# Query and key head packing in `proj_qk`: one full-height high/low split per pair of heads, with the key blocks assembled by DMA

A Trainium2 kernel in Tile, reviewed for correctness before it was run.

## The reference

~~~python
import jax, jax.numpy as jnp
from jax import lax
import numpy as np
D_MODEL = 1024
BATCH = 1
SEQ = 512
DEPTH = 2
CHUNK = 64
LEFT_CHUNKS = 8
BAND = (LEFT_CHUNKS + 1) * CHUNK
HEAD_DIM = 64
N_HEADS_A = 8
N_HEADS_C = 8
WIDTH_A = N_HEADS_A * HEAD_DIM
WIDTH_C = N_HEADS_C * HEAD_DIM
POOL_WINDOWS = (2, 4, 8, 16)
N_POOL_GROUPS = 4
POOL_GROUP_DIM = 128
WIDTH_B = N_POOL_GROUPS * POOL_GROUP_DIM
REL_CLIP = 128
N_REL = 2 * REL_CLIP + 1
N_BRANCHES = 3
D_FF = 2816
Q_BLOCK = 128
N_MOD = 9
EPS = 1e-6
NEG_INF = -1e30
SPLIT_SIZES = (WIDTH_A, WIDTH_A, WIDTH_A, WIDTH_B, WIDTH_C, WIDTH_C, WIDTH_C, N_HEADS_C, N_BRANCHES * D_MODEL)
D_IN = sum(SPLIT_SIZES)
SPLIT_POINTS = tuple(int(p) for p in np.cumsum(SPLIT_SIZES)[:-1])
kernel_name = "hybrid_chunk_causal_encoder"
def rms_norm(x, gain):
    xf = x.astype(jnp.float32)
    y = xf * lax.rsqrt(jnp.mean(xf * xf, axis=-1, keepdims=True) + EPS)
    return (y * gain.astype(jnp.float32)).astype(x.dtype)
def modulate(h, shift, scale):
    return h * (1 + scale[:, None, :]) + shift[:, None, :]
def swiglu(h, w_gate, w_up, w_down):
    return (jax.nn.silu(h @ w_gate) * (h @ w_up)) @ w_down
def chunked_relpos_attention(q, k, v, gq, gk, rel_bias):
    B, S, H, dh = q.shape
    nc = S // CHUNK
    qf = rms_norm(q, gq).astype(jnp.float32) * (dh ** -0.5)
    kf = rms_norm(k, gk).astype(jnp.float32)
    qc = qf.reshape(B, nc, CHUNK, H, dh)
    pad = ((0, 0), (LEFT_CHUNKS * CHUNK, 0), (0, 0), (0, 0))
    kp = jnp.pad(kf, pad).reshape(B, nc + LEFT_CHUNKS, CHUNK, H, dh)
    vp = jnp.pad(v, pad).reshape(B, nc + LEFT_CHUNKS, CHUNK, H, dh)
    band_idx = np.arange(nc)[:, None] + np.arange(LEFT_CHUNKS + 1)[None, :]
    kb = kp[:, band_idx].reshape(B, nc, BAND, H, dh)
    vb = vp[:, band_idx].reshape(B, nc, BAND, H, dh)
    logits = jnp.einsum('bnqhd,bnkhd->bhnqk', qc, kb)
    rel = np.arange(CHUNK)[:, None] + LEFT_CHUNKS * CHUNK - np.arange(BAND)[None, :]
    rel_idx = np.clip(rel, -REL_CLIP, REL_CLIP) + REL_CLIP
    bias = rel_bias[:, rel_idx].astype(jnp.float32)
    valid = np.repeat(band_idx >= LEFT_CHUNKS, CHUNK, axis=1)
    logits = jnp.where(valid[None, None, :, None, :], logits + bias[None, :, None], NEG_INF)
    p = jax.nn.softmax(logits, axis=-1).astype(v.dtype)
    out = jnp.einsum('bhnqk,bnkhd->bnqhd', p, vb)
    return out.reshape(B, S, H * dh)
def multiscale_pool(u, w_pool, pool_scale):
    B, S, _ = u.shape
    uf = u.astype(jnp.float32)
    cs = jnp.concatenate([jnp.zeros((B, 1, WIDTH_B), jnp.float32), jnp.cumsum(uf, axis=1)], axis=1)
    t = jnp.arange(S, dtype=jnp.float32)
    diffs = []
    for g, w in enumerate(POOL_WINDOWS):
        sl = slice(g * POOL_GROUP_DIM, (g + 1) * POOL_GROUP_DIM)
        csg = cs[:, :, sl]
        upper = csg[:, 1:]
        lower = jnp.pad(csg[:, :S + 1 - w], ((0, 0), (w - 1, 0), (0, 0)))
        count = jnp.minimum(t + 1, float(w))[None, :, None]
        diffs.append((upper - lower) / count - uf[:, :, sl])
    d = jnp.stack(diffs, axis=2).astype(u.dtype)
    y = jnp.einsum('bsgc,gce->bsge', d, w_pool).reshape(B, S, WIDTH_B)
    return y * pool_scale
def forgetting_attention(q, k, v, gq, gk, f_logit):
    B, S, H, dh = q.shape
    qf = rms_norm(q, gq).astype(jnp.float32) * (dh ** -0.5)
    kf = rms_norm(k, gk).astype(jnp.float32)
    cum_logf = jnp.cumsum(jax.nn.log_sigmoid(f_logit.astype(jnp.float32)), axis=1)
    cum_k = cum_logf.transpose(0, 2, 1)
    kpos = jnp.arange(S)
    def block(i):
        start = i * Q_BLOCK
        qb = lax.dynamic_slice_in_dim(qf, start, Q_BLOCK, axis=1)
        cq = lax.dynamic_slice_in_dim(cum_k, start, Q_BLOCK, axis=2)
        logits = jnp.einsum('bqhd,bkhd->bhqk', qb, kf) + (cq[..., None] - cum_k[:, :, None, :])
        qpos = start + jnp.arange(Q_BLOCK)
        mask = kpos[None, :] <= qpos[:, None]
        logits = jnp.where(mask[None, None], logits, NEG_INF)
        p = jax.nn.softmax(logits, axis=-1).astype(v.dtype)
        return jnp.einsum('bhqk,bkhd->bqhd', p, v)
    out = lax.map(block, jnp.arange(S // Q_BLOCK))
    return out.transpose(1, 0, 2, 3, 4).reshape(B, S, H * dh)
def hybrid_mixer(h, w_in, qk_gain, rel_bias, forget_bias, w_pool, pool_scale, w_branch, w_out):
    B, S, _ = h.shape
    proj = h @ w_in
    qa, ka, va, ub, qc, kc, vc, f_lin, g_lin = jnp.split(proj, SPLIT_POINTS, axis=-1)
    ha = lambda t: t.reshape(B, S, N_HEADS_A, HEAD_DIM)
    hc = lambda t: t.reshape(B, S, N_HEADS_C, HEAD_DIM)
    ya = chunked_relpos_attention(ha(qa), ha(ka), ha(va), qk_gain[0], qk_gain[1], rel_bias)
    yb = multiscale_pool(ub, w_pool, pool_scale)
    yc = forgetting_attention(hc(qc), hc(kc), hc(vc), qk_gain[2], qk_gain[3], f_lin + forget_bias)
    ys = jnp.stack([ya, yb, yc], axis=2)
    branch = jnp.einsum('bsnw,nwd->bsnd', ys, w_branch)
    gates = jax.nn.sigmoid(g_lin.reshape(B, S, N_BRANCHES, D_MODEL))
    merged = jnp.sum(gates * branch, axis=2)
    return merged @ w_out
def setup_inputs(seed: int = 0) -> dict:
    key = jax.random.key(seed)
    ks = jax.random.split(key, 18)
    nrm = lambda k, shape, s: jax.random.normal(k, shape, jnp.float32) * s
    return {
        "x": nrm(ks[0], (BATCH, SEQ, D_MODEL), 1.0),
        "c": nrm(ks[1], (BATCH, D_MODEL), 1.0),
        "w_ada": nrm(ks[2], (DEPTH, D_MODEL, N_MOD * D_MODEL), 0.5 * D_MODEL ** -0.5),
        "b_ada": nrm(ks[3], (DEPTH, N_MOD * D_MODEL), 0.02),
        "norm_gain": 1.0 + nrm(ks[4], (DEPTH, 3, D_MODEL), 0.05),
        "ffn_w_gate": nrm(ks[5], (DEPTH, 2, D_MODEL, D_FF), D_MODEL ** -0.5),
        "ffn_w_up": nrm(ks[6], (DEPTH, 2, D_MODEL, D_FF), D_MODEL ** -0.5),
        "ffn_w_down": nrm(ks[7], (DEPTH, 2, D_FF, D_MODEL), D_FF ** -0.5),
        "w_in": nrm(ks[8], (DEPTH, D_MODEL, D_IN), D_MODEL ** -0.5),
        "qk_gain": 1.0 + nrm(ks[9], (DEPTH, 4, HEAD_DIM), 0.05),
        "rel_bias": nrm(ks[10], (DEPTH, N_HEADS_A, N_REL), 0.5),
        "forget_bias": 1.0 + 3.0 * jax.random.uniform(ks[11], (DEPTH, N_HEADS_C), jnp.float32),
        "w_pool": nrm(ks[12], (DEPTH, N_POOL_GROUPS, POOL_GROUP_DIM, POOL_GROUP_DIM), POOL_GROUP_DIM ** -0.5),
        "pool_scale": 1.0 + nrm(ks[13], (DEPTH, WIDTH_B), 0.05),
        "w_branch": nrm(ks[14], (DEPTH, N_BRANCHES, WIDTH_A, D_MODEL), WIDTH_A ** -0.5),
        "w_out": nrm(ks[15], (DEPTH, D_MODEL, D_MODEL), D_MODEL ** -0.5),
    }
def reference(x, c, w_ada, b_ada, norm_gain, ffn_w_gate, ffn_w_up, ffn_w_down, w_in, qk_gain,
              rel_bias, forget_bias, w_pool, pool_scale, w_branch, w_out):
    B = x.shape[0]
    c_act = jax.nn.silu(c)
    for l in range(DEPTH):
        mod = (c_act @ w_ada[l] + b_ada[l]).reshape(B, N_MOD, D_MODEL)
        h = modulate(rms_norm(x, norm_gain[l, 0]), mod[:, 0], mod[:, 1])
        x = x + 0.5 * mod[:, 2][:, None, :] * swiglu(h, ffn_w_gate[l, 0], ffn_w_up[l, 0], ffn_w_down[l, 0])
        h = modulate(rms_norm(x, norm_gain[l, 1]), mod[:, 3], mod[:, 4])
        x = x + mod[:, 5][:, None, :] * hybrid_mixer(h, w_in[l], qk_gain[l], rel_bias[l], forget_bias[l],
                                                      w_pool[l], pool_scale[l], w_branch[l], w_out[l])
        h = modulate(rms_norm(x, norm_gain[l, 2]), mod[:, 6], mod[:, 7])
        x = x + 0.5 * mod[:, 8][:, None, :] * swiglu(h, ffn_w_gate[l, 1], ffn_w_up[l, 1], ffn_w_down[l, 1])
    return x
_drawn_inputs = setup_inputs
def setup_inputs(seed=0):
    import zlib
    import numpy as np
    out = dict(_drawn_inputs(seed))
    spreads = {}
    factors = {'norm_gain': 2.765, 'qk_gain': 8.0, 'rel_bias': 4.331, 'pool_scale': 5.154}
    for name, (base, spread) in spreads.items():
        noise = np.random.default_rng([zlib.crc32(name.encode()), seed]).standard_normal(out[name].shape)
        drawn = base * np.exp(spread * noise) if base else spread * noise
        out[name] = __import__('jax').numpy.asarray(drawn.astype(out[name].dtype))
    for name, factor in factors.items():
        out[name] = (out[name] * factor).astype(out[name].dtype)
    return out
~~~

## The kernel before

This version passed the check below.

Parts that the change does not touch are left out, as marked.

~~~python
import contextlib
import numpy as np
import concourse.bass as bass
import concourse.tile as tile
from concourse import mybir
from concourse.masks import make_identity
F32 = mybir.dt.float32
F32R = mybir.dt.float32r
I32 = mybir.dt.int32
AF = mybir.ActivationFunctionType
ALU = mybir.AluOpType
AX = mybir.AxisListType
P = 128
T = 512
D = 1024
KD = D // P
FF = 2816
KF = FF // P
L = 2
H = 8
HD = 64
NT = T // P
EPS = 1e-6
NEG = -1e30
BIG = 3.0e38
WINDOWS = (2, 4, 8, 16)
FVOFF = (0, 128, 384, 768)
FVLEN = 1280
def encoder_kernel(tc, xT, c, w_ada, b_ada, gains, w_gate, w_up, w_down, w_qkv, w_f, w_ubg,
# ... lines 30 to 32 left out
    def open_pool(**kw):
        p = tc.tile_pool(**kw)
# ... lines 35 to 42 left out
    NB, NRAW = 17, 2
# ... lines 44 to 46 left out
    def st(shape, dt, tag, bufs):
        return sb.tile(shape, dt, tag=tag, bufs=bufs, name=nm(tag))
    WIDE, ENTRY, NARROW = 0, 8, 16
# ... lines 50 to 66 left out
    def acc(shape=(P, T)):
        return ps.tile(list(shape), F32, tag="acc", bufs=4, name=nm("acc"))
    def mmt(shape=(P, T)):
        return ps.tile(list(shape), F32, tag="mm", bufs=4, name=nm("mm"))
# ... lines 71 to 117 left out
    ident = cp.tile([P, P], F32, name="ident")
    make_identity(nc, ident)
    ones = cp.tile([P, P], F32, name="ones")
    nc.vector.memset(ones, 1.0)
    silc = [st([P, D], F32, "b", NB)]
    sil_dram = dr.tile([1, D], F32, name="sil_dram")
# ... lines 124 to 142 left out
    badac = cp.tile([P, L, 9, KD], F32, name="badac")
    nc.sync.dma_start(badac, b_ada)
    gainc = cp.tile([P, L, 3, KD], F32, name="gainc")
    nc.sync.dma_start(gainc, gains)
    qkgc = cp.tile([P, L, 4], F32, name="qkgc")
    psc = cp.tile([P, L, 4], F32, name="psc")
    fbc = cp.tile([H, L], F32, name="fbc")
    icnt = cp.tile([P, 4, 16], F32, name="icnt")
    qg8 = cp.tile([P, L, 4], F32, name="qg8")
# ... lines 152 to 156 left out
    hhi = cp.tile([P, KD, T], F32R, name="hhi")
    hlo = cp.tile([P, KD, T], F32R, name="hlo")
    x_dram = dr.tile([4, P, 2 * T], F32, name="x_dram")
    fv_dram = [dr.tile([H, FVLEN], F32, name=f"fv_dram{l}") for l in range(L)]
# ... lines 161 to 187 left out
    KINDS = (0, 1, 2, 3, 4, 5, 7, 6, 8)
# ... lines 189 to 210 left out
    MOD_RATE = [1.0]
# ... lines 212 to 222 left out
    def side_work(side=True):
# ... lines 224 to 230 left out
        elif side and in_ffn[0] and mod_tag[0] != "raw":
            mod_credit[0] += MOD_RATE[0]
            while mod_credit[0] >= 1.0:
                mod_credit[0] -= 1.0
                mod_pop()
    def wchunk(src, shape, side=True, spare=None, lo_eng=None, place=WIDE):
        lo_eng = lo_eng or nc.vector
        if not rear[0]:
# ... lines 239 to 273 left out
    HALF = T // 2
    class Norm:
# ... lines 276 to 317 left out
        def back_start(self, hs, bank):
# ... lines 319 to 326 left out
            def piece(d):
# ... lines 328 to 330 left out
                hi = hhi[:, d, cols]
                a_ins = nc.scalar.activation(hi, t, AF.Identity, bias=b)
                v_ins = nc.vector.scalar_tensor_tensor(hlo[:, d, cols], t, b, hi.bitcast(F32),
                                                       op0=ALU.add, op1=ALU.subtract)
                gate["scalar"], gate["vector"] = a_ins.ins, v_ins.ins
                last["norm"] = v_ins.ins
            self.pieces[hs] = [lambda d=d: piece(d) for d in range(KD)]
            for d in range(KD):
                later(STEP * d, lambda d=d: self.pieces[hs].pop(0)() if len(self.pieces[hs]) == KD - d else None)
    def split_to(hi, lo, src):
        nc.scalar.copy(hi, src)
        nc.vector.tensor_tensor(lo, src, hi.bitcast(F32), op=ALU.subtract)
    def k_outer(chunk_src, nch, lhs_rhs, before_last=None):
        if before_last is None:
            parts, nheld = [(None, slice(0, T), [acc() for _ in range(4)])], 2
        else:
            parts = [(hs, slice(hs * HALF, (hs + 1) * HALF), [b((P, HALF)) for _ in range(4)])
                     for hs, b in enumerate((mmt, acc))]
            nheld = 3
        def go(part, j, chunks):
# ... lines 351 to 357 left out
        for c in range(nch):
# ... lines 359 to 368 left out
            else:
                held.append((c, hi, lo))
        if before_last is not None:
            quiet[0] = 5
# ... lines 373 to 380 left out
    def residual_tail(d, hs, acc_j, gate, nxt):
        cols = slice(0, T) if hs is None else slice(hs * HALF, (hs + 1) * HALF)
        x = xd(d)[:, cols]
        nc.vector.scalar_tensor_tensor(x, acc_j, gate, x, op0=ALU.mult, op1=ALU.add)
        if nxt is not None:
            nxt.norm.sq(d, hs)
# ... lines 387 to 391 left out
    STEP = 3
    T_FIRST, T_STEP = 40, 16
    T_FIRST1, T_STEP1 = 8, 7
    FIRST, SECOND = slice(0, HALF), slice(HALF, T)
    def minus(o, a, b):
        nc.vector.tensor_tensor(o, a, b, op=ALU.subtract)
    class Blocks:
        def __init__(self, xa=None, bias=None):
# ... lines 400 to 410 left out
        def h(self, q):
            if self.xa is None:
                self.full[q] = blk("v2", F32)
                k = slice(2 * q, 2 * q + 2)
                with after("norm"):
                    nc.vector.tensor_tensor(self.full[q], hhi[:, k, :].bitcast(F32), hlo[:, k, :].bitcast(F32),
                                            op=ALU.add)
            else:
                self.full[q] = self.xa[q]
                for a in range(2):
                    t = self.full[q][:, a, :]
                    nc.scalar.activation(t, t, AF.Identity, bias=self.bias[:, 2 * q + a:2 * q + a + 1])
        def t1_t3(self, m):
            b1, b2 = self.full[m], self.full[m + 2]
# ... lines 425 to 440 left out
    class Seven:
        def __init__(self, srcs, place, vtag="v2", stag="pta"):
            top, low = srcs
            self.place, self.stag = place, stag
            self.u = st([P, 2, 4, P], F32, "raw", NRAW)
            self.v = st([P, 2, 4, P], F32, vtag, {"v2": 4, "b": NB}[vtag])
            for tile_, parts in ((self.u, (low[:, :4], top[:, :4])), (self.v, (low[:, 4:], top[:, 4:]))):
                side_work()
                for i, part in enumerate(parts):
                    last["dma"] = nc.sync.dma_start(tile_[:, i], part).ins
        def put(self, name, pair, src):
            setattr(self, name, pair)
            act_(lambda: nc.scalar.copy(pair[0], src))
            vec_(lambda: nc.vector.tensor_tensor(pair[1], src, pair[0].bitcast(F32), op=ALU.subtract))
        def s1(self):
            vec_(lambda: nc.vector.tensor_tensor(self.u[:, 0], self.u[:, 0], self.v[:, 0], op=ALU.add))
        def a11(self):
            self.put("a", duo((4, P), "w", self.place), self.u[:, 1])
        def s234(self):
            vec_(lambda: nc.vector.tensor_tensor(self.u[:, 1], self.u[:, 0], self.u[:, 1], op=ALU.subtract))
            self.s34 = st([P, 2, 4, P], F32, self.stag, {"v2": 4, "pta": 1}[self.stag])
            s2 = self.u[:, 1].unsqueeze(1).to_broadcast([P, 2, 4, P])
            vec_(lambda: nc.vector.tensor_tensor(self.s34, self.v, s2, op=ALU.subtract))
        def pair12(self):
            self.put("p12", duo((2, 4, P), "ptb"), self.u)
        def second(self):
            self.put("b", duo((2, 4, P), "w", self.place), self.v)
        def pair34(self):
            self.put("p34", duo((2, 4, P), "ptb"), self.s34)
        def prepare(self, *last):
            for step in (self.s1, self.a11, self.s234, self.pair12) + (last or (self.second, self.pair34)):
                step()
        def left(self, name):
# ... lines 474 to 488 left out
    def stretch(pairs, blocks, acts):
# ... lines 490 to 493 left out
        tens = lambda o, a, b, op: vec_(lambda: nc.vector.tensor_tensor(o, a, b, op=op))
        snap = lambda o, src: act_(lambda: nc.scalar.copy(o, src))
        def use(up, half, part, silu, product):
            cols = slice(half * HALF, (half + 1) * HALF)
            if up:
                tens(product[:, cols], part, silu[:, cols], ALU.mult)
            else:
                act_(lambda: nc.scalar.activation(silu[:, cols], part, AF.Silu))
        def high(pr):
            a = blk("b")
            acts.append(a)
            snap(a[:, 0, :], pr)
            return a, pr
        def low(a, pr):
            tens(a[:, 1, :], pr, a[:, 0, :].bitcast(F32), ALU.subtract)
        before = None
        for n in range(len(srcs)):
# ... lines 511 to 513 left out
            if n + 2 < len(srcs):
                todo.append(Seven(srcs[n + 2], NARROW))
            x, y, w = [(mmt if up else acc)((P, HALF)) for _ in range(3)]
            c = st([P, 3, HALF], F32, "v2", 4)
            if not up:
                silu = [t1(T), t1(T)]
# ... lines 520 to 531 left out
            if split:
                split.append(high(before[2][1]))
                for pair in split:
                    low(*pair)
# ... lines 536 to 546 left out
            if nxt:
                nxt.second()
            go(x, "S3", "T3", False)
            snap(c[:, 1], x)
# ... lines 551 to 563 left out
    def apply(parts, func, **kw):
        o = t1(T)
        n = T // len(parts)
        for i, p in enumerate(parts):
            nc.scalar.activation(o[:, i * n:(i + 1) * n], p, func, **kw)
        return o
    class Ffn:
# ... lines 571 to 585 left out
        def act(self, n, pg, pu, sg=None):
# ... lines 587 to 590 left out
            m = T // len(parts)
            for i, p in enumerate(parts):
                cols = slice(i * m, (i + 1) * m)
                nc.vector.tensor_tensor(pr[:, cols], p, sg[:, cols], op=ALU.mult)
            a = blk("b")
            split_to(a[:, 0, :], a[:, 1, :], pr)
            return a
        def run(self, nxt):
            l, s, ms = self.l, self.s, self.ms
            in_ffn[0] = True
            mod_tag[0] = "v2"
            parts = ((0, 6), (6, 8), (14, 8))
            for part, (f0, nf) in enumerate(parts):
                rear[0] = False
                acts = []
# ... lines 606 to 610 left out
                elif part == 0:
# ... lines 612 to 623 left out
                    u1 = self.gate_up(1, 1)
                    acts.append(self.act(0, pg, pu))
                    pu1 = mmt()
                    self.unit(pu1, u1)
                    acts.append(self.act(1, pg1, pu1))
                    n = 2
                    blocks = Blocks(self.norm.xa, modc[:, l, 3 * ms])
# ... lines 631 to 635 left out
                while n < direct:
# ... lines 637 to 642 left out
                    self.unit(pu, u)
                    acts.append(self.act(n, pg, pu))
                    n += 1
                if not opening:
# ... lines 647 to 651 left out
                for c0 in (0, T):
                    def src(c):
                        r0 = (f0 + 2 * c) * P
                        return w_down[l, s, r0:r0 + 2 * P, c0:c0 + T].rearrange("(k p) c -> p k c", p=P)
# ... lines 656 to 659 left out
                    if last and c0 == 0 and nxt is not None:
                        nxt.prefetch("v2")
                        mod_tag[0], MOD_RATE[0] = "b", 2.0
                    split = last and c0 > 0
                    hook = None
                    if split:
                        hook = nxt.prefetch_weights if nxt is not None else (lambda: None)
                    for j, hs, o in k_outer(src, nf // 2, ops, hook):
                        d = c0 // P + j
                        mod_need(l, 3 * ms + 2, c0 // P + 4)
# ... lines 670 to 673 left out
        def start(self):
# ... lines 675 to 683 left out
            for t in range(NT):
                mm(pv[:, t:t + 1], ssum[:, t * P:(t + 1) * P], ones[:, 0:1], start=True, stop=True)
            rows, chunks, tbs = {}, {}, {}
            def load(d):
                for j in range(2):
                    rows[j, d] = st([P, D], F32, "v2", 4)
                    nc.sync.dma_start(rows[j, d], w_ada[l, j, d])
                raw = st([P, 6, P], F32, "raw", NRAW)
                last["dma"] = nc.sync.dma_start(raw, w_first[d]).ins
                chunks[d] = raw, *duo((6, P))
            def dot(j, d):
                raw = rows.pop((j, d))
                m = modc[:, l, j, d:d + 1]
                vec_(lambda: nc.vector.tensor_tensor_reduce(out=raw, in0=raw, in1=silc[0], scale=1.0,
                                                            scalar=badac[:, l, j, d:d + 1], op0=ALU.mult,
                                                            op1=ALU.add, accum_out=m))
                if j == 1:
                    g = gainc[:, l, 0, d:d + 1]
                    act_(lambda: nc.scalar.activation(apre[:, l, 0, d:d + 1], m, AF.Identity, scale=g, bias=g))
            def cast(d):
                raw, hi, _ = chunks[d]
                act_(lambda: nc.scalar.copy(hi, raw))
            def rest(d, eng):
                raw, hi, lo = chunks[d]
                return eng.tensor_tensor(lo, raw, hi.bitcast(F32), op=ALU.subtract)
            def low(d):
                tb = tbs.pop(d)
                return vec_(lambda: nc.vector.tensor_tensor(hlo[:, d, :], tb, hhi[:, d, :].bitcast(F32),
                                                            op=ALU.subtract))
            load(0)
            dot(0, 0)
            cast(0)
            v = st([P, NT], F32, "nt_v4", 1)
            with tc.issue_after(order["vec"]):
                nc.vector.tensor_scalar(v, pv, 1.0 / D, EPS, op0=ALU.mult, op1=ALU.add)
            r = rsqrt(v, NT)
            dg = st([P, NT, P], F32, "ssum", 1)
            for t in range(NT):
                if t % 2:
                    act_(lambda: nc.scalar.activation(dg[:, t, :], ident, AF.Copy, scale=r[:, t:t + 1]))
                else:
                    vec_(lambda: nc.vector.tensor_scalar(dg[:, t, :], ident, r[:, t:t + 1], None, op0=ALU.mult))
            rb = mmt()
            mm(rb, ones, dg.rearrange("p a b -> p (a b)"), start=True, stop=True)
# ... lines 728 to 742 left out
            for d in range(KD):
                if d:
                    load(d)
                    cast(d)
                    rest(d, nc.gpsimd)
                    dot(0, d)
                dot(1, d)
                if d == 0:
                    vec_(lambda: rest(0, nc.vector))
                t = t1(T)
                vec_(lambda: nc.vector.tensor_tensor(t, rb, xd(d), op=ALU.mult))
                if d:
                    low(d - 1)
                a, b = apre[:, l, 0, d:d + 1], modc[:, l, 0, d:d + 1]
                act_(lambda: nc.scalar.activation(hhi[:, d, :], t, AF.Identity, scale=a, bias=b))
                tbs[d] = mmt()
                act_(lambda: nc.scalar.activation(tbs[d], t, AF.Identity, scale=a, bias=b))
                high_products(d)
                if d:
# ... lines 762 to 772 left out
    def proj(l, col, evac, pre=None, norm=None):
# ... lines 774 to 808 left out
        for t in range(NT):
            if col == 2 and t == NT - 1:
                ahead.append(qkv_chunk(l, 3, 0))
            for c, hi, lo in held:
                for kk in range(2):
                    three(t, 2 * c + kk, hi[:, kk, :], lo[:, kk, :])
                    yield
            evac(t, accs[t])
    def triple2(o, lh, ll, rh, rl, start, stop):
        triple(o, lh, ll, rh, rl, start, stop)
    def proj_v(l, col, tag, res):
        vt = [None] * NT
        def evac(t, a):
            b = st([P, H, 2, HD], F32R, tag, 4)
            a3 = a.rearrange("p (h d) -> p h d", h=H)
            for odd in range(2):
                hi, lo = b[:, odd::2, odd, :], b[:, odd::2, 1 - odd, :]
                last["values cast"] = nc.scalar.copy(hi, a3[:, odd::2, :]).ins
                last["values"] = nc.vector.tensor_tensor(lo, a3[:, odd::2, :], hi.bitcast(F32), op=ALU.subtract).ins
            vt[t] = b
        yield from proj(l, col, evac)
        res.extend(vt)
    def proj_qk(l, col, gcol, is_q, res, pre=None, norm=None):
        qs = []
        def evac(t, a):
            if t == 0:
                qs.extend((st([P, NT, T], F32, "ptb", 2), st([P, NT, H], F32, "qss", 1)))
            qn, ss = qs
            nc.scalar.copy(qn[:, t, :], a)
            sq = t2(T)
            nc.scalar.activation(sq, qn[:, t, :], AF.Square)
            nc.vector.tensor_reduce(ss[:, t, :], sq.rearrange("p (h d) -> p h d", h=H), axis=AX.X, op=ALU.add)
        yield from proj(l, col, evac, pre, norm)
        qn, ss = qs
        norm_of = {}
        def first():
            v = st([P, NT * H], F32, "nt_v32", 2)
            nc.vector.tensor_scalar(v, ss.rearrange("p t h -> p (t h)"), 1.0 / HD, EPS, op0=ALU.mult, op1=ALU.add)
            norm_of["steps"] = rsqrt_steps(v, NT * H)
            next(norm_of["steps"])
        def step():
            norm_of["r"] = next(norm_of["steps"])
        def scale(t):
            q3 = qn[:, t, :].rearrange("p (h d) -> p h d", h=H)
            r = norm_of["r"][:, t * H:(t + 1) * H].unsqueeze(2).to_broadcast([P, H, HD])
            nc.vector.tensor_tensor(q3, q3, r, op=ALU.mult)
        def turn(p):
            pt = mmt()
            for t in range(NT):
                nc.tensor.transpose(pt[:, t * P:(t + 1) * P], qn[:, t, p * P:(p + 1) * P], ident)
            pe[0] += 2.2
            b = blk("b")
            first, second = slice(0, HD), slice(HD, P)
            if is_q:
                even = blk("b")
                nc.scalar.activation(b[:, 0, :], pt, AF.Identity, scale=gcol)
                nc.vector.scalar_tensor_tensor(b[:, 1, :], pt, gcol, b[:, 0, :].bitcast(F32),
                                               op0=ALU.mult, op1=ALU.subtract)
                for o, rows, own in ((even, first, first), (even, second, first), (b, first, second)):
                    nc.gpsimd.dma_start(o[rows].bitcast(F32), b[own].bitcast(F32))
                res.append((even, b))
                return
            for odd, (own, other) in enumerate(((first, second), (second, first))):
                dst = b[:, odd, :]
                gc = gcol[own, :]
                nc.scalar.activation(dst[own, :], pt[own, :], AF.Identity, scale=gc)
                nc.vector.scalar_tensor_tensor(dst[other, :], pt[own, :], gc, dst[own, :].bitcast(F32),
                                               op0=ALU.mult, op1=ALU.subtract)
            res.append(b)
        todo = [first, step, step, step] + [lambda t=t: scale(t) for t in range(NT)]
        todo += [lambda p=p: turn(p) for p in range(4)]
        turns.append(todo)
        for n in range(8):
            later(PACE * n, lambda n=n: todo.pop(0)() if len(todo) == 12 - n else None)
        def ready(p):
            if len(todo) >= 4 - p:
                if heads[0] < (Q_GATE if is_q else K_GATE)[p]:
                    later(8, lambda: ready(p))
                else:
                    while len(todo) >= 4 - p:
                        todo.pop(0)()
        for p in range(4):
            later(TURN + (12 if col == 1 else 0) + 12 * p, lambda p=p: ready(p))
    turns = []
    heads = [2 * H]
    TURN = 52
    PACE = 5
    Q_GATE, K_GATE = (2, 3, 4, 5), (6, 7, 8, 9)
    def finish_turns(upto=3):
        for todo in turns:
            while len(todo) >= 4 - upto:
                todo.pop(0)()
    def forget(l):
        raw = st([P, KD, H], F32, "yl", 1)
        nc.sync.dma_start(raw, w_f[l])
        f2 = st([P, KD, 40], F32R, "ssum", 1)
        nc.gpsimd.memset(f2.bitcast(F32), 0.0)
        split_to(f2[:, :, :H], f2[:, :, 32:32 + H], raw)
        pf = mmt()
        for k in range(KD):
            poll()
            mm(pf[:40, :], f2[:, k, :], hhi[:, k, :], start=(k == 0), stop=False)
            mm(pf[:40, :], f2[:, k, :], hlo[:, k, :], start=False, stop=(k == KD - 1))
            pe[0] += 2.0
        z = t1(T)[:H, :]
        nc.scalar.copy(z, pf[32:32 + H, :])
        nc.vector.scalar_tensor_tensor(z, pf[:H, :], fbc[:, l:l + 1], z, op0=ALU.add, op1=ALU.add)
        a = t2(T)[:H, :]
        nc.vector.scalar_tensor_tensor(a, z, -1.0, z, op0=ALU.mult, op1=ALU.min)
        nc.scalar.activation(a, a, AF.Exp)
        nc.vector.tensor_scalar(a, a, 1.0, None, op0=ALU.add)
        nc.scalar.activation(a, a, AF.Ln)
        nc.vector.scalar_tensor_tensor(z, z, 0.0, a, op0=ALU.min, op1=ALU.subtract)
        cum = t2(T)[:H, :]
        nc.vector.tensor_tensor_scan(cum, z, z, 0.0, op0=ALU.add, op1=ALU.bypass)
        fv = st([H, 768], F32, "strip", 2)
        fz = st([H, T], F32, "ssum", 1)
        for i in range(NT):
            n = (i + 1) * P
            o = fv[:, FVOFF[i]:FVOFF[i] + n] if i < 3 else fz
            nc.vector.tensor_scalar(o, cum[:, :n], -1.0, cum[:, i * P:i * P + 1], op0=ALU.mult, op1=ALU.add)
        nc.sync.dma_start(fv_dram[l][:, :768], fv)
        nc.sync.dma_start(fv_dram[l][:, 768:], fz)
        yield
    def causal(dg):
        nc.gpsimd.affine_select(dg, dg, pattern=[[-1, P]], base=0, channel_multiplier=1,
                                compare_op=ALU.is_ge, fill=NEG)
    def strip_a(l, h):
        s = st([P, 768], F32, "strip", 2)
        nc.sync.dma_start(s[:, :T], rel[l, h])
        yield
        nc.gpsimd.memset(s[0:64, T - 64:T], NEG)
        r = [s[:, T - (i + 1) * P:T] for i in range(NT)]
        yield r
# ... lines 943 to 957 left out
    def attention(qs, ks, vs, strip, ys, filler, budget, group):
        open_pt = {}
        def logits(h, i, strips):
            p, off = divmod(h, 2)
            odd = h % 2
            q, k = qs[p][odd], ks[p]
            n = (i + 1) * P
            s = mmt()
            mm(s[:, :n], q[:, 0, i * P:(i + 1) * P], k[:, odd, :n], start=True, stop=False)
            mm(s[:, :n], q[:, 1, i * P:(i + 1) * P], k[:, odd, :n], start=False, stop=True)
            lg = t1(T)[:, :n]
            mx = st([P, 1], F32, "mx", 4)
            nc.vector.tensor_tensor_reduce(out=lg, in0=s[:, :n], in1=strips[i], scale=-1.0, scalar=BIG,
                                           op0=ALU.add, op1=ALU.min, accum_out=mx)
            pr = t2(T)[:, :n]
            sm = st([P, 1], F32, "sm", 4)
            nc.scalar.activation(pr, lg, AF.Exp, bias=mx, scale=-1.0, accum_out=sm)
            rs = st([P, 1], F32, "rs", 4)
            nc.vector.reciprocal(rs, sm)
            eng = nc.vector if i == NT - 1 else nc.gpsimd
            eng.tensor_scalar(pr, pr, rs, None, op0=ALU.mult)
            pe[0] += 0.5 * (i + 1.5)
            later(LAG_T, lambda: turn(h, i, pr), group)
        def turn(h, i, pr):
            half, c = divmod(i, 2)
            nj = 2 * half + 2
            if c == 0:
                open_pt[h] = st([P, 2, nj, 256], F32R, "ptb" if half else "pta", 2 if half else 1)
            pt = open_pt[h]
            tp = mmt()
            for j in range(i + 1):
                nc.tensor.transpose(tp[:, j * P:(j + 1) * P], pr[:, j * P:(j + 1) * P], ident)
            tv = tp[:, :(i + 1) * P].rearrange("p (j q) -> p j q", q=P)
            dh = pt[:, 0, :i + 1, c * P:(c + 1) * P]
            dl = pt[:, 1, :i + 1, c * P:(c + 1) * P]
            nc.scalar.copy(dh, tv)
            nc.vector.tensor_tensor(dl, tv, dh.bitcast(F32), op=ALU.subtract)
            pe[0] += 0.55 * (i + 1)
            if c == 1:
                later(LAG_V, lambda: weigh(h, half, pt), group)
        def weigh(h, half, pt):
            p, off = divmod(h, 2)
            rows = slice(off * HD, off * HD + HD)
            other = slice(HD - off * HD, 2 * HD - off * HD)
            if off == 0 and half == 0:
                ys.append(blk("b"))
            y = ys[p]
            o = mmt((P, HALF))
            nj = 2 * half + 2
            for j in range(nj):
                q0 = P if j == nj - 1 else 0
                v2 = vs[j][:, h, :, :].rearrange("p a d -> p (a d)")
                mm(o[:, q0:], v2, pt[:, 0, j, q0:], start=(j == 0), stop=False)
                mm(o[:, q0:], v2, pt[:, 1, j, q0:], start=False, stop=(j == nj - 1))
            cols = slice(half * HALF, (half + 1) * HALF)
            yl = st([P, HALF], F32, "yl", 1)
            nc.scalar.copy(yl[rows, :], o[other, :])
            nc.vector.tensor_tensor(yl[rows, :], o[rows, :], yl[rows, :], op=ALU.add)
            nc.scalar.copy(y[rows, 0, cols], yl[rows, :])
            nc.gpsimd.tensor_tensor(y[rows, 1, cols], yl[rows, :], y[rows, 0, cols].bitcast(F32), op=ALU.subtract)
            pe[0] += 1.0 * nj
        ahead = strip(0)
# ... lines 1020 to 1042 left out
    LAG_T, LAG_V = 30, 14
    def pool_in(l, g):
# ... lines 1045 to 1048 left out
        u = st([P, T + 16], F32, "b", NB)
        nc.gpsimd.memset(u[:, :16], 0.0)
        nc.scalar.copy(u[:, 16:], pu)
        return u
    def pool_front(l, g, u):
# ... lines 1054 to 1056 left out
        while step < w:
            nx = st([P, T + 16], F32, "strip", 2)
            nc.gpsimd.memset(nx[:, :16], 0.0)
            vec_(lambda nx=nx, cur=cur, step=step: nc.vector.tensor_tensor(
                nx[:, 16:], cur[:, 16:], cur[:, 16 - step:T + 16 - step], op=ALU.add))
            cur = nx
            step *= 2
        hd = st([P, 16], F32, "hd", 1)
        vec_(lambda: nc.vector.tensor_tensor(hd, cur[:, 16:32], icnt[:, g, :], op=ALU.mult))
        df = st([P, T], F32, "ssum", 1)
        vec_(lambda: nc.vector.scalar_tensor_tensor(df[:, 16:], cur[:, 32:], 1.0 / w, u[:, 32:], op0=ALU.mult,
                                                    op1=ALU.subtract))
        vec_(lambda: nc.vector.tensor_tensor(df[:, :16], hd, u[:, 16:32], op=ALU.subtract))
        return df
    def pool_split(df):
        b = blk("b")
        act_(lambda: nc.scalar.copy(b[:, 0, :], df))
        vec_(lambda: nc.vector.tensor_tensor(b[:, 1, :], df, b[:, 0, :].bitcast(F32), op=ALU.subtract))
        return b
    def pool_back(l, g, b, wp, ys):
# ... lines 1077 to 1079 left out
        sc = psc[:, l, g:g + 1]
        act_(lambda: nc.scalar.activation(y[:, 0, :], py, AF.Identity, scale=sc))
        vec_(lambda: nc.vector.scalar_tensor_tensor(y[:, 1, :], py, sc, y[:, 0, :].bitcast(F32), op0=ALU.mult,
                                                    op1=ALU.subtract))
        ys[g] = y
    def wpool_load(l):
# ... lines 1086 to 1090 left out
    def merge_units(l, n, ys, put, tiles=KD):
        wb = [None]
        gates = {}
        def gate_of(d):
            branch = lambda: wchunk(w_branch[l, n, d:d + 2].rearrange("a p k c -> p a k c"), (2, 4, P))
            first = n == 0 and d == 0
            if d % 2 == 0 and not first:
                wb[0] = branch()
            gh, gl = wchunk(w_ubg[l, 4 + n * KD + d], (KD, P))
            if first:
                wb[0] = branch()
            pg = gates[d] = acc()
# ... lines 1103 to 1105 left out
        for d in range(tiles):
# ... lines 1107 to 1112 left out
            th = t1(T)
            nc.scalar.activation(th, pg, AF.Tanh, scale=0.5)
            pb = acc()
            if n == 0 and d == 0:
# ... lines 1117 to 1120 left out
            put(d, pb, th)
    def merge_pairs(l, jobs, first, blocks):
        gates = lambda n, d: [w_ubg[l, 4 + n * KD + d + i] for i in range(2)]
        tens = lambda o, a, b, op: vec_(lambda: nc.vector.tensor_tensor(o, a, b, op=op))
        snap = lambda o, src: act_(lambda: nc.scalar.copy(o, src))
        todo = [first, Seven(gates(*jobs[1][:2]), ENTRY, stag="v2")]
        for q, (n, d, ys, put, early, middle, late, behind) in enumerate(jobs):
            now = todo.pop(0)
            nxt = todo[0] if todo else None
            step = lambda name: getattr(nxt, name)() if nxt else None
            x, y, w = [acc((P, HALF)) for _ in range(3)]
            c = st([P, 3, HALF], F32, "v2", 4)
            th = [t1(T), t1(T)]
            go = lambda o, left, right, start: add_product(o, now.left(left), blocks.operand(right), start)
            def tanh(i, half, part):
                o = th[i][:, half * HALF:(half + 1) * HALF]
                act_(lambda: nc.scalar.activation(o, part, AF.Tanh, scale=0.5))
            go(x, "A11", "B11", True)
            step("s1")
# ... lines 1140 to 1147 left out
            snap(wb[0], raw)
            tens(wb[1], raw, wb[0].bitcast(F32), ALU.subtract)
            go(x, "S2", "T2", False)
            snap(c[:, 0], x)
            step("pair12")
            if q + 2 < len(jobs):
                todo.append(Seven(gates(*jobs[q + 2][:2]), ENTRY, stag="v2"))
            for fn in early:
                fn()
# ... lines 1157 to 1169 left out
            tanh(1, 0, x)
            step("second")
            for fn in late:
                fn()
# ... lines 1174 to 1185 left out
    class Mixer:
# ... lines 1187 to 1191 left out
        def prefetch_weights(self):
            self.pre = [qkv_chunk(self.l, 0, c, spare=t) for c, t in enumerate(("ptb", "ptb", "b"))]
        def run(self, nxt):
            l = self.l
            in_ffn[0] = False
            mod_flush()
            for b in range(4):
                nc.gpsimd.dma_start(x_dram[b], x_blocks[b].rearrange("p a t -> p (a t)"))
            g = qkgc[:, l, :]
            g8 = qg8[:, l, :]
# ... lines 1202 to 1210 left out
            def fill_a():
                yield from proj_qk(l, 3, g8[:, 2:3], True, qc)
                yield from proj_qk(l, 4, g[:, 3:4], False, kc)
                yield from proj_v(l, 5, "v2", vc)
            attention(qa, ka, va, lambda h: strip_a(l, h), ya, fill_a(), FILL_A, "a")
            m = []
            def put_a(d, pb, th):
                if d % 2 == 0:
                    m.append(blk("xv", F32))
                nc.vector.scalar_tensor_tensor(m[d // 2][:, d % 2, :], th, 1.0, pb, op0=ALU.add, op1=ALU.mult)
            def put_c(d, pb, th):
                md = m[d // 2][:, d % 2, :]
                tmp = t2(T)
                vec_(lambda: nc.vector.scalar_tensor_tensor(tmp, th, 1.0, pb, op0=ALU.add, op1=ALU.mult))
                vec_(lambda: nc.vector.tensor_tensor(md, md, tmp, op=ALU.add))
            mh, waiting = [], []
            def split_merged():
                md, b = waiting.pop(0)
                act_(lambda: nc.scalar.copy(b[:, 0, :], md))
                vec_(lambda: nc.vector.tensor_tensor(b[:, 1, :], md, b[:, 0, :].bitcast(F32), op=ALU.subtract))
            def put_b(d, pb, th):
                put_c(d, pb, th)
                if waiting:
                    split_merged()
                mh.append(blk("v2" if d in (4, 5) else "b"))
                waiting.append((m[d // 2][:, d % 2, :], mh[-1]))
            ubs = {}
            def fill_c():
# ... lines 1239 to 1254 left out
            def back(gi):
                return lambda: pool_back(l, gi, parts[gi], wp, yb)
            for n, _ in enumerate(merge_units(l, 2, yc, put_c, 2)):
                if n == 0:
                    front(3)()
# ... lines 1260 to 1265 left out
                elif n == 12:
                    first = Seven([w_ubg[l, 4 + 2 * KD + 2 + i] for i in range(2)], ENTRY, stag="v2")
                elif n == 14:
                    first.prepare(first.pair34)
            first.second()
            jobs = [(2, 2, yc, put_c, [], [], [back(3), back(2)], [front(1)]),
                    (2, 4, yc, put_c, [cast(1)], [], [back(1)], [front(0)]),
                    (2, 6, yc, put_c, [cast(0)], [], [back(0)], [])]
            def rows(dots, *tags):
                def go():
                    mod_flush(len(loaded) - dots)
# ... lines 1277 to 1280 left out
            def reload():
                silc[0] = st([P, D], F32, "b", NB)
                nc.sync.dma_start(silc[0], sil_dram.broadcast_to([P, D]))
                rows(0, "pta", "b")()
            jobs += [(1, 0, yb, put_b, [reload], [], [], [rows(2, "b", "pta")]),
                     (1, 2, yb, put_b, [], [rows(1)], [], [rows(1, "pta")]),
                     (1, 4, yb, put_b, [], [rows(1, "pta")], [], []),
                     (1, 6, yb, put_b, [], [rows(1, "pta")], [], [])]
            hold[0], mod_tag[0] = True, "pta"
            merge_pairs(l, jobs, first, blocks)
            split_merged()
            poll(True)
# ... lines 1293 to 1299 left out
            for c0 in (0, T):
                def src(c):
                    return w_out[l, 2 * c * P:(2 * c + 2) * P, c0:c0 + T].rearrange("(k p) c -> p k c", p=P)
                def ops(hi, lo, kt, j):
                    return (hi[:, j * P:(j + 1) * P], lo[:, j * P:(j + 1) * P], mh[kt][:, 0, :], mh[kt][:, 1, :])
                if c0 == 0:
                    nxt.prefetch("b")
                for j, hs, o in k_outer(src, 4, ops, nxt.prefetch_weights if c0 else None):
                    d = c0 // P + j
                    residual_tail(d, hs, o, modc[:, l, 5, d:d + 1], nxt)
    FILL_A, FILL_C = 9.0, 9.0
    phases = []
    for l in range(L):
        phases += [Ffn(l, 0), Mixer(l), Ffn(l, 1)]
    for i, ph in enumerate(phases):
        ph.run(phases[i + 1] if i + 1 < len(phases) else None)
    poll(True)
    for p in reversed(pools):
        p.__exit__(None, None, None)
_NAMES = ["xT", "c", "w_ada", "b_ada", "gains", "w_gate", "w_up", "w_down", "w_qkv", "w_f", "w_ubg",
          "qk_gain", "rel", "fbias", "w_pool", "pool_scale", "w_branch", "w_out", "inv_cnt", "w_first"]
def _layout(i):
# ... lines 1322 to 1346 left out
    r["inv_cnt"] = np.broadcast_to((1.0 / cnt).astype(np.float32), (P, 4, 16))
    first = [a[n][0, 0, :, :3 * P] for n in ("ffn_w_gate", "ffn_w_up")]
    r["w_first"] = np.concatenate(first, axis=1).reshape(KD, P, 6, P)
    return [np.ascontiguousarray(r[n]) for n in _NAMES]
def kernel(**inputs):
# ... lines 1352 to 1357 left out
    for name, a in zip(_NAMES, _layout(inputs)):
        arrays[f"in_{name}_dram"] = a
        args.append(nc.dram_tensor(f"in_{name}_dram", a.shape, _mybir.dt.from_np(a.dtype), kind="ExternalInput").ap())
    args.append(nc.dram_tensor("out_0_dram", (P, KD, T), _mybir.dt.from_np(np.dtype("float32")),
# ... lines 1362 to 1368 left out
~~~

## The change

The change gives queries and keys the same split in `turn`: one ScalarE activation writes the rounded high part of all 128 partitions, and one VectorE instruction writes the remainder. The key path previously used four half-height compute instructions. It now keeps the remainder in a temporary tile and lets three GpSimd DMAs move 64-partition halves into the packed layout that `logits` expects. This should take instructions off ScalarE and VectorE, which are busy with softmax work while the projections fill in.

~~~diff
--- before.py
+++ after.py
@@ -857,25 +857,21 @@
             for t in range(NT):
                 nc.tensor.transpose(pt[:, t * P:(t + 1) * P], qn[:, t, p * P:(p + 1) * P], ident)
             pe[0] += 2.2
             b = blk("b")
+            lo = b[:, 1, :] if is_q else st([P, T], F32R, "v2", 4)
+            nc.scalar.activation(b[:, 0, :], pt, AF.Identity, scale=gcol)
+            nc.vector.scalar_tensor_tensor(lo, pt, gcol, b[:, 0, :].bitcast(F32), op0=ALU.mult, op1=ALU.subtract)
             first, second = slice(0, HD), slice(HD, P)
             if is_q:
                 even = blk("b")
-                nc.scalar.activation(b[:, 0, :], pt, AF.Identity, scale=gcol)
-                nc.vector.scalar_tensor_tensor(b[:, 1, :], pt, gcol, b[:, 0, :].bitcast(F32),
-                                               op0=ALU.mult, op1=ALU.subtract)
-                for o, rows, own in ((even, first, first), (even, second, first), (b, first, second)):
-                    nc.gpsimd.dma_start(o[rows].bitcast(F32), b[own].bitcast(F32))
+                moves = ((even[first], b[first]), (even[second], b[first]), (b[first], b[second]))
                 res.append((even, b))
-                return
-            for odd, (own, other) in enumerate(((first, second), (second, first))):
-                dst = b[:, odd, :]
-                gc = gcol[own, :]
-                nc.scalar.activation(dst[own, :], pt[own, :], AF.Identity, scale=gc)
-                nc.vector.scalar_tensor_tensor(dst[other, :], pt[own, :], gc, dst[own, :].bitcast(F32),
-                                               op0=ALU.mult, op1=ALU.subtract)
-            res.append(b)
+            else:
+                moves = ((b[second, 1, :], b[second, 0, :]), (b[second, 0, :], lo[first]), (b[first, 1, :], lo[second]))
+                res.append(b)
+            for o, src in moves:
+                nc.gpsimd.dma_start(o.bitcast(F32), src.bitcast(F32))
         todo = [first, step, step, step] + [lambda t=t: scale(t) for t in range(NT)]
         todo += [lambda p=p: turn(p) for p in range(4)]
         turns.append(todo)
         for n in range(8):
~~~

## The check

The check is the build for the chip, then a run in the instruction-level simulator with its race detector on. The run must end, and the outputs must be finite and agree with the reference within bounds. The ways it can end:

A. it passes
B. a data race: two accesses to the same memory (SBUF, PSUM or DRAM) that nothing orders, a PSUM bank conflict among them
C. a semaphore race: a wait that different increments can meet, or an increment or clear that is not ordered with a wait and can change what the wait sees
D. deadlock or hang: instructions wait on each other for ever, whether the build finds the cycle, the simulator stops, or the run times out
E. NaN or inf turns up in an output or on the way
F. wrong values: finite, but they differ from the reference by more than the check allows
G. a read of memory that was never written or still holds another tile's data, or an access out of bounds
H. the build refuses the kernel: no space, an operand or instruction that the hardware rules do not allow, or a check of the builder such as low-precision accumulation
I. the chip stops the program with an error

## The review, before the run

**Layout.** The old key block was `b[:,0]` = (hi0; lo0) and `b[:,1]` = (lo1; hi1). The new code first writes `b[:,0]` = (hi0; hi1) and `lo` = (lo0; lo1). The moves then put hi1 into `b[second,1]`, lo0 into `b[second,0]` and lo1 into `b[first,1]`. The final block is identical, so `k[:, odd, :n]` in `logits` reads what it read before.

**Order of the moves.** The first move reads `b[second, 0, :]` and the second overwrites it. Both go through Tile, which tracks the write-after-read. The query path already relied on the same pattern: `b[first]` is read twice and then written.

**Types and shapes.** `lo` is F32R `[P, T]`. Each DMA of the key path bitcasts both sides to F32 and moves `[64, 512]`, so no cast is asked of the DMA. The rounding instruction and its operands are unchanged, so the numerics are too.

**PSUM and coverage.** `pt` is read by ScalarE, then by VectorE, which depends on `b[:, 0, :]`. Every quarter of `b` is written before a matmul reads it. Partition shifts move from VectorE to DMA, which is legal.

**Slots of `v2`.** This is the place that deserves the least trust. The key path now adds `st([P, T], F32R, "v2", 4)`, and the tag has four slots. In the mixer, `proj_v(l, 5, "v2", vc)` also allocates four tiles of that tag through `st([P, H, 2, HD], F32R, tag, 4)`. Those tiles live until the last `weigh` of the second attention, because `vs[j]` is read there for every head.

The remaining question is whether every `lo` of column 4 comes before the `vc` tiles. `fill_a` runs columns 3, 4 and 5 as filler of the first attention. One projection is 32 calls of `three`, about 96 units of `pe`. Three projections make 288 units, and 32 steps at `FILL_A = 9.0` also make 288. Column 4 therefore ends near head 5.3 and column 5 near the end of head 7, with its four evacuations in the last part.

The key turns are delayed on purpose: `TURN = 52`, then `K_GATE = (6, 7, 8, 9)` tested against `heads[0]`. The first attention has only eight heads and `heads` starts at `2 * H`, so the count appears to run across both attentions. Turns 0 and 1 can precede the `vc` evacuations, and their `lo` slots come back once the DMAs finish. Turn 3, and probably turn 2, comes after all four `vc` tiles have been written.

That `lo` is then a fifth live `v2` tile:
- Its first write waits for a `vc` tile to be released.
- That release waits for the last `weigh` of the second attention.
- That `weigh` needs the logits of heads 6 and 7.
- Those logits need key block 3, which needs `lo`.

This is a closed cycle. Reordering ready work cannot break it, because tiles of one tag take slots in code order. The old code had no such edge, since it took only `blk("b")` there.

**What could save it.** The attention driver and the callers of `finish_turns` are not shown. If column 4's turns were all forced before column 5's evacuations, four slots would suffice. Gates of 8 and 9 would then have no purpose, and `fill_a` itself contains no such call.

**Column 1.** The same temporary is taken before the first attention. `vc` does not yet exist, and no other long-lived `v2` holder is visible then, so this use looks safe.

**SBUF space.** `lo` is 2 KiB per partition. The tag already holds 4 KiB tiles, so no slot grows.

Chances: A 0.18, B 0.02, C 0.01, D 0.72, E 0.01, F 0.02, G 0.02, H 0.02, I 0.00.

Forecast: D

## The result

The version deadlocked.

~~~text
DeadlockException: Deadlock detected!
Tile v2_1098_5956 (needed by I-5958, InstTensorScalarPtr from kernel.py::863) is waiting for a slot of tag 'v2' of pool 'sb' (bufs=4); all of that tag's slots are held by v2_1019_5653, v2_1031_5700, v2_1047_5753, v2_1054_5801.
Tile strip_1444_7331 (needed by I-7332, InstMemset from kernel.py::1055) is waiting for a slot of tag 'strip' of pool 'sb' (bufs=2); all of that tag's slots are held by strip_1297_6711, strip_1340_6874.
Tile ssum_1360_6957 (needed by I-6958, InstDMACopy from kernel.py::950) is waiting for a slot of tag 'ssum' of pool 'sb' (bufs=1); all of that tag's slots are held by ssum_1317_6794.
Tile acc_1413_7158 (needed by I-7159, InstMatmult from kernel.py::107) is waiting for a slot of tag 'acc' of pool 'ps' (bufs=4); all of that tag's slots are held by acc_1328_6822, acc_1358_6933, acc_1370_6981, acc_1400_7091.
Tile w_1434_7280 (needed by I-7281, InstTensorCopy from kernel.py::250) is waiting for a slot of tag 'w' of pool 'sb' (bufs=3); all of that tag's slots are held by w_1412_7155, w_1418_7194, w_1426_7237.
Tile raw_1441_7322 (needed by I-7323, InstDMACopy from kernel.py::241) is waiting for a slot of tag 'raw' of pool 'sb' (bufs=2); all of that tag's slots are held by raw_1433_7278, raw_1439_7317.
If the tiles on a line above must be live at the same time, raise bufs= for their tag or give some of them another tag.
  line 1359, in kernel: with _tile.TileContext(nc) as tc:
~~~

## The repair

A later version passed the same check. Against the failing version:

~~~diff
--- before.py
+++ after.py
@@ -852,19 +852,19 @@
             q3 = qn[:, t, :].rearrange("p (h d) -> p h d", h=H)
             r = norm_of["r"][:, t * H:(t + 1) * H].unsqueeze(2).to_broadcast([P, H, HD])
             nc.vector.tensor_tensor(q3, q3, r, op=ALU.mult)
         def turn(p):
             pt = mmt()
             for t in range(NT):
                 nc.tensor.transpose(pt[:, t * P:(t + 1) * P], qn[:, t, p * P:(p + 1) * P], ident)
             pe[0] += 2.2
             b = blk("b")
-            lo = b[:, 1, :] if is_q else st([P, T], F32R, "v2", 4)
+            lo = b[:, 1, :] if is_q else st([P, T], F32R, *(("v2", 4) if col == 1 else ("t2", 3)))
             nc.scalar.activation(b[:, 0, :], pt, AF.Identity, scale=gcol)
             nc.vector.scalar_tensor_tensor(lo, pt, gcol, b[:, 0, :].bitcast(F32), op0=ALU.mult, op1=ALU.subtract)
             first, second = slice(0, HD), slice(HD, P)
             if is_q:
                 even = blk("b")
                 moves = ((even[first], b[first]), (even[second], b[first]), (b[first], b[second]))
                 res.append((even, b))
             else:
                 moves = ((b[second, 1, :], b[second, 0, :]), (b[second, 0, :], lo[first]), (b[first, 1, :], lo[second]))
~~~

## Why

The change gives each key turn a temporary it did not have before: `lo = b[:, 1, :] if is_q else st([P, T], F32R, "v2", 4)`. Before, the key path allocated only `blk("b")` in SBUF at this place.

The tool names the `scalar_tensor_tensor` that writes `lo`. Counting down from the hunk header, line 857 is the transpose loop, 861 is `lo` and 863 is the VectorE instruction. That matches `InstTensorScalarPtr from kernel.py::863`.

**Holders, earlier in code order.** The waiting tile is `v2_1098_5956`. All four slots are held by tiles with lower numbers: `v2_1019_5653`, `v2_1031_5700`, `v2_1047_5753` and `v2_1054_5801`. The message does not say which line made them. The code shown offers one fit, `proj_v(l, 5, "v2", vc)`, which allocates one `st([P, H, 2, HD], F32R, tag, 4)` per `t`, four in all. They live until their last reader, `v2 = vs[j][:, h, :, :]` in `weigh`, which takes them for every head of the second attention.

**Waiter, later in code order.** Key turns of column 4 are held back by `if heads[0] < (Q_GATE if is_q else K_GATE)[p]:`, with key gates of 6 to 9. The waiting tile is numbered after all four holders, so at least one of these turns is traced after the value tiles. Its `lo` is the fifth `v2` tile alive.

**The cycle:**
- `lo` waits for a value tile's slot.
- That slot is freed only after the last `weigh`.
- The `weigh` of heads 2p and 2p+1 needs their `logits`, which read key block p.
- Key block p is filled by `(b[second, 0, :], lo[first])` and `(b[first, 1, :], lo[second])`, so it needs `lo`.

This closes for any p, because the value tiles are read for all heads. Tiles of one tag take slots in code order, so reordering ready work cannot break it.

**The other waits.** The lines for `strip`, `ssum`, `acc`, `w` and `raw` all name waiting tiles and instructions numbered after I-5958. The only one of these places that is printed is the `memset` of `nx` in `pool_front` (line 1055); lines 950, 107, 250 and 241 are left out. They read as work queued behind the stall. The repair touches none of those tags, and the build then succeeds.

**The repair.** Only one expression changes: `*(("v2", 4) if col == 1 else ("t2", 3))`.
- Column 4's `lo` moves to `t2`. The visible `t2(T)` tiles there are short-lived, such as `sq` and `pr`, and `pr` is released by its own `turn`. Those traced before a key turn depend at most on earlier key blocks and not on this `lo`. The edge from `lo` back to the value tiles is gone, so this cures the fault and does not silence the check.
- Column 1 keeps `v2`. That projection comes before column 5's value tiles of this layer exist, and the passing run shows its slots suffice. This also places the fault in column 4.

The full-height split, the `moves` tuples and the GpSimd DMAs are unchanged in the passing version. They bring in `lo` and the key block's need for it, but the fault lies in the tag that `lo` takes; their values and ordering pass the check. Raising `bufs` for `v2`, which the tool suggests, was not run. It would cost another 4 KiB slot per partition, and whether that space exists is not shown.

The evidence does not settle which p, or which layer, the stuck tile belongs to. The driver that advances `heads` and calls `finish_turns` is left out.

## On a chip

No program came out of the build, so nothing reached a chip. The fault is still not a checker's objection: the cycle lies in the code's own dependences, and if such waits were emitted VectorE would wait for a slot that only its own result can free. The Trainium skill's page on debugging hangs lists an unsatisfiable set of dependencies among the causes of a hang; the rest follows from the code.

## The review in hindsight

The review was right, in both the letter and the cause. The deciding step was to look for other long-lived users of tag `v2`, and to find that `proj_v(l, 5, "v2", vc)` fills all four slots until the last `weigh`. It then asked whether every column 4 `lo` comes before them, and used `K_GATE` and the filler pace to argue that it does not.

It also separated column 1 as safe, and the repair confirms this by leaving that column in `v2`. The layout checks are confirmed by the later version, which keeps the same moves.

One point is more specific than the run supports. "Turn 3, and probably turn 2, comes after all four `vc` tiles have been written" rests on a driver that is left out, and the tool's message does not name the turn. The argument did not need it: any column 4 key turn traced after the value tiles closes the same cycle.

## What to carry to other kernels

When a change adds a temporary under an existing tag, list every other tile of that tag, count its slots, and find each tile's last reader. A temporary that lives for a moment still deadlocks if long-lived tiles traced earlier hold every slot and their last reader needs the temporary's result. Where work is deferred by gates or queues, use the order in which the code is traced, not the order in which functions are defined, and check each caller of a shared helper separately.
